# A change to a kernel

A Trainium2 kernel in raw Bass. Each change is traced through the code before it is run; then its result is given, and at the end why.

## The inputs

From the reference program:

~~~python
D_MODEL = 1024
BATCH = 1
SEQ = 1024
DEPTH = 1
DEC_BATCH = 8
DEC_SEQ = 1
PAST_LEN = 1024
PAGE_SIZE = 128
MIX_WIDTH = D_MODEL
HEAD_DIM = 64
CONV_A_WIDTH = MIX_WIDTH // 4
CONV_A_KERNEL = 31
H_DELTA = (3 * MIX_WIDTH) // (8 * HEAD_DIM)
H_FOX = (3 * MIX_WIDTH) // (8 * HEAD_DIM)
DELTA_WIDTH = H_DELTA * HEAD_DIM
FOX_WIDTH = H_FOX * HEAD_DIM
SHORT_CONV = 4
DELTA_CHUNK = 64
Q_BLOCK = 128
FORGET_BIAS_INIT = 2.0
D_FF = ((-(-8 * D_MODEL // 3) + 255) // 256) * 256
SPLITS = [
    CONV_A_WIDTH,
    2 * CONV_A_WIDTH,
    2 * CONV_A_WIDTH + 3 * DELTA_WIDTH,
    2 * CONV_A_WIDTH + 4 * DELTA_WIDTH,
    2 * CONV_A_WIDTH + 4 * DELTA_WIDTH + H_DELTA,
    2 * CONV_A_WIDTH + 4 * DELTA_WIDTH + 2 * H_DELTA,
    2 * CONV_A_WIDTH + 4 * DELTA_WIDTH + 2 * H_DELTA + 3 * FOX_WIDTH,
]
N_IN = SPLITS[-1] + H_FOX
kernel_name = 'hymba_conformer_gdn_fox_step'
~~~

The reference program's inputs, by name, type and shape:

~~~text
x_prompt: float32 [1, 1024, 1024]
x_sample: float32 [8, 1, 1024]
cache_k: float32 [1, 80, 128, 6, 64]
cache_v: float32 [1, 80, 128, 6, 64]
cache_logf: float32 [1, 80, 128, 6]
page_table: int32 [8, 8]
state_conv_a: float32 [1, 8, 30, 256]
state_conv_b: float32 [1, 8, 3, 1152]
state_delta: float32 [1, 8, 6, 64, 64]
w_in: float32 [1, 1024, 3218]
conv_a_w: float32 [1, 31, 256]
conv_a_b: float32 [1, 256]
ln_a_g: float32 [1, 256]
ln_a_b: float32 [1, 256]
conv_b_w: float32 [1, 4, 1152]
a_log: float32 [1, 6]
dt_bias: float32 [1, 6]
norm_b_g: float32 [1, 64]
f_bias: float32 [1, 6]
w_out: float32 [1, 1024, 1024]
g_pre_mix: float32 [1, 1024]
g_post_mix: float32 [1, 1024]
g_pre_ffn: float32 [1, 1024]
g_post_ffn: float32 [1, 1024]
w_gate: float32 [1, 1024, 2816]
w_up: float32 [1, 1024, 2816]
w_down: float32 [1, 2816, 1024]
~~~

## The kernel

This version passes the check below. Parts that the changes do not touch are left out, as marked.

~~~python
from contextlib import ExitStack
import concourse.bass as bass
import numpy as np
from concourse import mybir
F32 = mybir.dt.float32
F32R = mybir.dt.float32r
I32 = mybir.dt.int32
ALU = mybir.AluOpType
ACT = mybir.ActivationFunctionType
AX_X = mybir.AxisListType.X
P = 128
D = 1024
SEQ = 1024
NS = 8
T = SEQ + NS
KD = D // P
# ... lines 17 to 20 left out
HD = 64
H = 6
PAIRS = H // 2
DW = H * HD
# ... lines 25 to 29 left out
NC = SEQ // P
# ... lines 31 to 37 left out
NV = DW + 3 * H
FIRST_TILES = COL_BETA // P
QC_TILES = 2 * DW // P
NPROJ = FIRST_TILES + QC_TILES
T_A, T_GATE, T_QB, T_KB, T_VB, T_Z, T_QC, T_KC = 0, 2, 4, 7, 10, 13, 16, 19
# ... lines 43 to 52 left out
O_VTOK = O_CONST + 16640
O_PROJ = O_VTOK + 9 * NV * 4 + 24
O_H = O_PROJ + NPROJ * T * 4
O_W = O_H + 2 * KD * T * 4
O_END = 229344
COLS = KD * T * 4
# ... lines 59 to 72 left out
def semaphores(nc, ctx, *names):
    got = [nc.alloc_semaphore(n) for n in names]
    ctx.own.extend(got)
    return got
def constants(nc, m):
    off = O_CONST
# ... lines 79 to 114 left out
    at = nc.alloc_sbuf_tensor_at
# ... lines 116 to 121 left out
    off = past + 288
# ... lines 123 to 129 left out
def first_delta_tensors(nc, m):
    tile = [P, 2 * PAIRS, HD]
    size = 2 * PAIRS * HD * 4
    at = nc.alloc_sbuf_tensor_at
# ... lines 134 to 140 left out
    m.d_second_rows = at("d_second_rows", [P, 2, 2 * PAIRS, HD], F32, offset=O_PROJ + T_A * T * 4 + 3 * size)
    m.d_near = O_PROJ + T_A * T * 4 + 5 * size
    assert 5 * size <= (T_GATE - T_A) * T * 4
    m.d_far = O_W + 2 * size
    assert 2 * size <= 4096 and 2 * size <= T * 4
def output_weights(nc, m):
# ... lines 147 to 153 stand in the diff
    assert lo_at[3] + 4096 <= O_FOX
    m.o_hi = at("mo_o_hi", [P, KD, D], F32R, offset=far)
# ... lines 156 to 161 stand in the diff
    eng.dma_start(to, cache[0, bass.ds(page, 1)].rearrange("a t h d -> (a t) (h d)")).then_inc(signal, 16)
def load_pages(eng, m, cache, b, to, signal):
# ... lines 164 to 170 left out
def load_bias(eng, m, h, to, signal):
    line = m.c_dram[h * NC:(h + 1) * NC].rearrange("t p -> (t p)").unsqueeze(0)
    eng.dma_start(to[:], line.to_broadcast([P, SEQ])).then_inc(signal, 16)
class RowNorm:
    def __init__(self, nc, ctx, tag, off):
        at = nc.alloc_sbuf_tensor_at
        self.sums, self.mean, self.root, self.work = [
            at(f"{tag}_{t}", [P, NC + 1], F32, offset=off + n * 64) for n, t in enumerate(("sums", "mean", "root", "work"))]
        self.squared, self.with_eps, self.rooted, self.inverted, self.chain = semaphores(
            nc, ctx, *[f"{tag}_{n}" for n in ("squared", "with_eps", "rooted", "inverted", "chain")])
        self.steps = 0
    def square(self, act, src, junk, c, n):
        act.activation(junk, src, ACT.Square, accum_out=self.sums[0:n, c:c + 1]).then_inc(self.squared, 1)
# ... lines 184 to 207 left out
    def factor(self, c, n):
        return self.root[0:n, c:c + 1]
# ... lines 210 to 228 left out
        at = nc.alloc_sbuf_tensor_at
# ... lines 230 to 233 left out
def load_norm_rows(nc, m, h_hi, h_lo):
    with Phase(nc) as ctx:
        at = nc.alloc_sbuf_tensor_at
        tiles = NC + 1
        rows_of = lambda c: P if c < NC else NS
        tokens = lambda c: slice(c * P, c * P + rows_of(c))
        off = O_PROJ
# ... lines 241 to 254 left out
        ps = ctx.enter_context(nc.psum_tensor("ps_rows", [P, 4, 512], F32))
        (ident_in, g_in, const_in, params_in, gate_cols_in, w_hi_cut, w_lo_cut, scaled, turned, hi_done, lo_done, multiplied, copied,
         cleared, cols_turned, cols_done, warm, next_cut) = semaphores(
# ... lines 258 to 260 left out
        x_in = semaphores(nc, ctx, *[f"x_in{n}" for n in range(4)])
        w_in = semaphores(nc, ctx, *[f"wv_in{k}" for k in range(KD)])
        w = m.w_in[0].rearrange("(k p) n -> p k n", p=P)
        with nc.Block() as block:
            @block.sync
            def _(sp):
# ... lines 267 to 272 left out
                sp.dma_start(g_rows[:], m.g_pre_mix[0:1, :].to_broadcast([P, D])).then_inc(g_in, 16)
                sp.dma_start(m.ident[:], m.tables[0]).then_inc(ident_in, 16)
                sp.dma_start(raw[:, :, DW + H:NV], w[:, :, COL_BETA:COL_QC]).then_inc(gate_cols_in, 16)
                for k in range(KD):
                    sp.dma_start(raw[:, k, 0:DW + H], w[:, k, COL_VC:N_IN]).then_inc(w_in[k], 16)
# ... lines 278 to 314 left out
            def _(act):
                def square(c):
                    n = rows_of(c)
                    act.wait_ge(x_in[c % 4], 16 * (c // 4 + 1))
                    if c >= 3:
                        act.wait_ge(turned, c - 2)
                    norm.square(act, x[c % 4][0:n], xs[c % 3][0:n], c, n)
                    norm.take_root(act, c, c, n)
# ... lines 323 to 326 left out
                def copy_rows(c):
# ... lines 328 to 331 left out
                    act.copy(m.vtok[0:n, c], ps[0:n, c % 4, 0:NV]).then_inc(copied, 1)
# ... lines 333 to 437 left out
def project_and_convolve(nc, m, h_hi, h_lo, begun):
    with Phase(nc) as ctx:
        at = nc.alloc_sbuf_tensor_at
# ... lines 441 to 502 left out
        main = [ctx.enter_context(nc.psum_tensor(f"pc_main{s}", [P, NG, 512], F32)) for s in range(2)]
        side = [ctx.enter_context(nc.psum_tensor(f"pc_side{s}", [P, 512], F32)) for s in range(2)]
        (w_hi, w_lo, multiplied, act_out, conv_links, b_conv, b_raw, silu_done, squared, u_done, zeroed, a_conv,
         a_samples, b_samples, states_in, sum_rooted, sum_inverted, a_squared, a_eps, a_rooted,
         a_inverted, a_centred, a_scaled, filled, emptied_dve, emptied_act, chain, stored, a_stored, b_stored) = semaphores(
# ... lines 508 to 512 left out
        k_stored = semaphores(nc, ctx, *[f"pc_k_stored{b0}" for b0 in range(2)])
        args, exps, ones, logs, gates_done, later_summed, own_done, k_own_stored, gates_stored, inv_hi, head_cut = semaphores(
            nc, ctx, *["gt_" + n for n in ("args", "exps", "ones", "logs", "done", "later_summed", "own_done", "k_own_stored", "stored", "inv_hi", "head_cut")])
        cum_exps, beta_exp_done = semaphores(nc, ctx, "gt_cum_exps", "gt_beta_exp")
        (first_kept, first_argued, first_decayed, first_scaled, first_q_exp, first_qd, first_lower, first_qk, first_chosen,
         first_t_done) = semaphores(nc, ctx, *["d0_" + n for n in (
# ... lines 519 to 557 left out
        def wait_emptied(eng, n):
            count = len([i for i in range(n + 1) if on_dve(i) == on_dve(n)])
            eng.wait_ge(emptied_dve if on_dve(n) else emptied_act, count)
# ... lines 561 to 565 left out
        with nc.Block() as block:
            @block.sync
            def _(sp):
# ... lines 569 to 574 left out
                sp.dma_start(m.o_v_p[0, 0].rearrange("(c p) h d -> p c (h d)", p=P), m.vtok[:, 0:NC, 0:DW]).then_inc(
                    stored, 16)
                sp.dma_start(m.o_v_s[0, :, 0].rearrange("b h d -> b (h d)"), m.vtok[0:NS, NC, 0:DW]).then_inc(
# ... lines 578 to 638 left out
            def _(pe):
                def fill(n):
# ... lines 641 to 728 left out
                    elif kind == "c_sum":
# ... lines 730 to 732 left out
                        for t0 in range(1, NC):
                            last = pe.matmul(c_of(t0), m.ones[:], logf[:, 0:NC - t0], start=False, stop=(t0 == NC - 1),
                                             skip_group_check=True)
# ... lines 736 to 780 left out
            def _(act):
# ... lines 782 to 824 left out
                def conv_rows(g):
                    bank = empty("b_rows", g)
                    act.copy(b_rows[:, g * DW:(g + 1) * DW], bank[0:KB - 1 + NS, 0:DW]).then_inc(emptied_act, 1)
# ... lines 828 to 922 left out
            def _(dve):
# ... lines 924 to 950 left out
                def conv(s):
                    j = s - CONV[0]
                    ps, tile = main[s % 2], m.proj[:, T_QB + j]
# ... lines 954 to 959 left out
                    dve.tensor_copy(raw_b[:, j], ps[:, 2, SEQ - KB + 1 - 2 * TG:TG]).then_inc(b_raw, 1)
# ... lines 961 to 1137 left out
def delta_rule(nc, m):
    with Phase(nc) as ctx:
        at = nc.alloc_sbuf_tensor_at
# ... lines 1141 to 1168 left out
        ps = ctx.enter_context(nc.psum_tensor("dl_ps", [P, 8, 512], F32))
        heads = lambda b: ps[:, b, 0:W].rearrange("p (n t) -> p n t", n=2 * PAIRS)
        stage = (4, 5)
        update, out = 6, 7
# ... lines 1173 to 1180 left out
        (state_zero, keep_ready, qd_ready, diff_added, gram_done, rows_done, uw_done, ws_done, s_done,
         o_done, q_spread, q_exp_done, decay_done, u_copied, w_copied, o_copied, q_copied,
         beta_decayed, lt_done, qk_done, ke_done, kd_done, vb_done, v_new_done, s_added, keys_used,
         first_masked, tt_init, q_zeroed, q_high, q_low) = semaphores(nc, ctx, *["dl_" + n for n in names])
        slot_names = ("x_done", "tt_done", "x_copied", "t_added", "t_turned")
        x_done, tt_done, x_copied, t_added, t_turned = [
            semaphores(nc, ctx, *[f"dl_{n}{s}" for s in range(2)]) for n in slot_names]
        keys_in = semaphores(nc, ctx, *[f"dl_keys_in{p}" for p in range(3)])
        scored = semaphores(nc, ctx, *[f"dl_scored{p}" for p in range(3)])
# ... lines 1190 to 1195 left out
        with nc.Block() as block:
# ... lines 1197 to 1218 left out
            def _(act):
# ... lines 1220 to 1223 left out
                def copy_query(c):
# ... lines 1225 to 1227 left out
                    act.copy(q_rows[:], ps[:, 2 * (c % 2) + 1, 0:DW]).then_inc(q_copied, 1)
# ... lines 1229 to 1246 left out
                def copy_out(c):
                    act.wait_ge(o_done, 2 * c + 2)
                    act.copy(m.yT[:, 2:2 + PAIRS, c * P:(c + 1) * P].rearrange("p i (b t) -> p i b t", b=2),
                             ps[:, out, 0:W].rearrange("p (b i t) -> p i b t", b=2, i=PAIRS)).then_inc(o_copied, 1)
# ... lines 1251 to 1340 left out
            def _(dve):
# ... lines 1342 to 1378 left out
                def new_state(c, b):
                    n = 2 * c + b
                    dve.wait_ge(s_done, n + 1)
# ... lines 1382 to 1416 left out
                def decay_keys(c):
                    dve.wait_ge(rows_done, c + 1)
                    if c >= 2:
                        dve.wait_ge(s_done, 2 * (c - 2) + 2)
# ... lines 1421 to 1463 left out
            def _(pe):
# ... lines 1465 to 1529 left out
                def from_state(c, b):
# ... lines 1531 to 1543 left out
                    for i in range(PAIRS):
                        for e in range(2):
                            pe.matmul(heads(out)[half(e), b * PAIRS + i], m.state[half(e), i],
                                      qd[c % 4][half(e), b * PAIRS + i], start=(i == 0), stop=False,
                                      skip_group_check=True)
                def from_values(c, b):
# ... lines 1550 to 1554 left out
                    last.then_inc(s_done, 1)
                    for i in range(PAIRS):
                        for e in range(2):
                            last = pe.matmul(heads(out)[half(e), b * PAIRS + i], v_new[half(e), i],
                                             qk[c % 4][half(e), b * PAIRS + i], start=False, stop=True,
                                             skip_group_check=True)
# ... lines 1561 to 1600 left out
def attend(nc, m):
    with Phase(nc) as ctx:
        at = nc.alloc_sbuf_tensor_at
        off = O_H + KD * T * 4
        N = NS * H
        QUAD = NS // 2
        PARTS = (range(0, 3), range(3, 6), range(6, NPAGE))
        PIECES = [(s, r) for s in range(2) for r in range(len(PARTS))]
        ROOM = QUAD * len(PARTS[0])
# ... lines 1610 to 1621 left out
        U = len(units)
# ... lines 1623 to 1629 left out
        off = shared
# ... lines 1631 to 1638 left out
        off = O_TAIL_KV + 2 * SEQ * 4
# ... lines 1640 to 1643 left out
        assert off <= O_FOX - 2560, off
        off = O_FOX - 2560
        hl = [put(f"hl{s}", [P, 512], F32R) for s in range(2)]
        sq_last = put("sq_last", [P, PAIRS, P])
        assert off <= O_FOX + 2 * NS * NPAGE * H * 4, off
# ... lines 1649 to 1658 stand in the diff
        half = lambda e: slice(e * HD, (e + 1) * HD)
        flat = lambda t: t.rearrange("p b g h -> p (b g h)")
        last_chunk = slice(T - P, T)
        wide = lambda g: slice(g * 512, (g + 1) * 512)
        (s_done, masked, maxed, exp_done, filled, emptied_dve, emptied_act, pv_done, y_done, p_padded, sample_mixed,
         qkv_copied, inv_done) = semaphores(
             nc, ctx, *["at_" + n for n in (
                 "s_done", "masked", "maxed", "exp_done", "filled", "emptied_dve", "emptied_act", "pv_done", "y_done",
                 "p_padded", "sample_mixed", "qkv_copied", "inv_done")])
        (states_in, ab_ready, keys_ready, logf_added, peaked, diag_done, shifted, p_done, den_summed, dx_used, decayed,
         stored, squared, small_ready, rooted, inverted, hl_zeroed, hi_done, chain, topped, den_chain, gated) = semaphores(
             nc, ctx, *["as_" + n for n in (
                 "states_in", "ab_ready", "keys_ready", "logf_added", "peaked", "diag_done", "shifted", "p_done",
# ... lines 1672 to 1677 stand in the diff
        plan[0] = [("square", 0), ("peak",)]
        plan[1] = [("square", 1), ("top",), ("sums", 0)]
        plan[2] = [("square", 2), ("sums", 1)]
        plan[3] = [("sums", 2), ("den_sum",), ("values", 0, 0)]
        plan[4] = [("dx", 0), ("recip", 0, 1)]
        plan[5] = [("den",), ("dx", 1), ("tot", 0, 1)]
        plan[6] = [("dx", 2), ("fin", 0, 1)]
# ... lines 1685 to 1712 left out
        for u, (j, i) in enumerate(units):
            blocks = 2 * (i + 1)
# ... lines 1715 to 1733 left out
        def wait_filled(eng, what):
            eng.wait_ge(filled, place[what] + 1)
        def wait_emptied(eng, what):
            n = place[what]
            eng.wait_ge(emptied_act if by_act[n] else emptied_dve, sum(a == by_act[n] for a in by_act[:n + 1]))
        with nc.Block() as block:
            @block.sync
            def _(sp):
# ... lines 1742 to 1759 left out
                wait_filled(sp, ("values", 0, 0))
# ... lines 1761 to 1768 left out
                for e in range(2):
                    load_bias(sp, m, 4 + e, third_bias[e], bias_in[2])
# ... lines 1771 to 1779 stand in the diff
                    j, i = units[u]
                    if i == NC - 1:
# ... lines 1782 to 1787 left out
                def beside(what):
# ... lines 1789 to 1796 left out
                    elif what[0] == "norm":
# ... lines 1798 to 1800 left out
                        pool.tensor_tensor(part, part, m.proj[:, T_Z + i, wide(g)], ALU.mult).then_inc(gated, 1)
                    elif what[0] == "norm_last":
                        wait_emptied(pool, what)
                        part = m.yT[:, 2:2 + PAIRS, SEQ:T]
                        pool.tensor_tensor(part, part, m.proj[:, T_Z:T_Z + PAIRS, SEQ:T], ALU.mult).then_inc(gated, 1)
# ... lines 1806 to 1822 left out
            def _(pe):
                def scores(u):
# ... lines 1825 to 1828 left out
                    for b in range(0, n, 512):
                        w = min(512, n - b)
                        for e in range(2):
                            mm = pe.matmul(scores_of(e)[:, b:b + w], m.proj[half(e), T_QC + j, i * P:(i + 1) * P],
                                           m.proj[half(e), T_KC + j, b:b + w], start=True, stop=True)
                            if b + w == n:
                                mm.then_inc(s_done, 1)
                def fill(n):
# ... lines 1837 to 1840 left out
                    if kind == "turn":
                        u, b0, b1 = what[1:]
                        blocks = units[u][1] + 1
                        pe.wait_ge(exp_done, 2 * u + (b1 - 1) // blocks + 1)
# ... lines 1845 to 1924 left out
                    elif kind == "values":
# ... lines 1926 to 1931 left out
                        for k, g in enumerate(PARTS[r]):
                            for c in range(QUAD):
                                p0 = ((QUAD * s + c) * NPAGE + g) * H
                                last = pe.matmul(bank[c * 32:(c + 1) * 32, 0:DW], m.fs_p_wide[:, p0:p0 + 32],
                                                 sample_values[n % 2][:, c, k], start=(k == 0), stop=(k == len(PARTS[r]) - 1),
                                                 skip_group_check=True)
                    else:
                        wait_emptied(pe, ("values", what[1], len(PARTS) - 1))
# ... lines 1940 to 1942 left out
                def values(u):
# ... lines 1944 to 1948 left out
                    for b in range(i + 1):
                        for e in range(2):
                            last = pe.matmul(out[half(e)], m.vtok[:, b, j * P + e * HD:j * P + (e + 1) * HD],
# ... lines 1952 to 1957 stand in the diff
                for u in range(U):
                    if u + 1 < U:
                        scores(u + 1)
                    for n in of_step[u]:
# ... lines 1962 to 1970 stand in the diff
                if u == 0:
                    eng.wait_ge(qkv_copied, 1)
# ... lines 1973 to 1976 left out
            def _(act):
# ... lines 1978 to 2019 left out
                def beside(what):
# ... lines 2021 to 2024 left out
                    elif what[0] == "square":
                        act.wait_ge(qkv_copied, 1)
                        act.activation(sq[:, what[1]], m.yT[:, 2 + what[1], 0:SEQ], ACT.Square).then_inc(squared, 1)
                    elif what == ("o", 1):
                        wait_emptied(act, what)
                        act.wait_ge(p_done, 2)
                        act.activation(sq_last[:], m.yT[:, 2:2 + PAIRS, last_chunk], ACT.Square).then_inc(squared, 1)
# ... lines 2032 to 2034 left out
                act.copy(qkv[:], m.proj[:, T_QB:T_QB + 3 * PAIRS, SEQ:T]).then_inc(qkv_copied, 1)
# ... lines 2036 to 2041 left out
                for u in range(U):
                    mine = [n for n in of_step[u] if by_act[n] or items[n][0] in HL]
                    ahead = mine[:1], mine[1:2], mine[2:]
                    for k in range(3):
# ... lines 2046 to 2050 left out
                        if k < 2 and u + 1 < U:
                            exponents(u + 1, k)
                    for what in plan[u]:
                        beside(what)
                    if u == U - 4:
# ... lines 2056 to 2061 stand in the diff
                den_step = Chain(dve, den_chain)
                def shift(u, e):
                    j, i = units[u]
                    dve.wait_ge(s_done, 2 * u + e + 1)
# ... lines 2066 to 2071 left out
                def finish(u):
                    j, i = units[u]
                    dve.wait_ge(pv_done, u + 1)
                    dve.tensor_copy(m.yT[:, 5 + j, i * P:(i + 1) * P], out).then_inc(y_done, 1)
                def mix_samples():
                    mixed = Chain(dve, sample_mixed)
# ... lines 2078 to 2087 left out
                def empty(n):
# ... lines 2089 to 2112 left out
                    elif kind == "values":
                        wait_emptied(dve, ("values", what[1], what[2] - 1))
                        dve.tensor_tensor(rows[:], rows[:], bank[:, 0:DW], ALU.add).then_inc(emptied_dve, 1)
# ... lines 2116 to 2174 left out
                for u in range(U):
                    mine = [n for n in of_step[u] if not by_act[n]]
                    ahead = [], mine[:1], mine[1:]
                    for k in range(3):
                        for n in ahead[k]:
                            empty(n)
                        if k < 2 and u + 1 < U:
# ... lines 2182 to 2184 left out
                    if u >= 1:
                        finish(u - 1)
# ... lines 2187 to 2194 stand in the diff
def mix_and_feed(nc, m):
    with Phase(nc) as ctx:
        at = nc.alloc_sbuf_tensor_at
        tiles = NC + 1
        chunk_at = (NC,) + tuple(range(NC))
        rows_of = lambda c: P if c < NC else NS
        tokens = lambda c: slice(c * P, c * P + rows_of(c))
        rows_at = lambda p: rows_of(chunk_at[p])
        tokens_at = lambda p: tokens(chunk_at[p])
# ... lines 2204 to 2207 left out
        KH = KD // 2
        BLOCK = KH * TH * 4
        STAT = KH * P * 4
        near, next_to, mid, far = O_PROJ, O_PROJ + COLS, O_PROJ + 2 * COLS, O_H + COLS
        x = [at(f"mo_x{s}", [P, D], F32, offset=O_VTOK + s * 4096) for s in range(2)]
        mix_g = at("mo_mix_g", [P, D], F32, offset=O_VTOK + 8192)
        post = RowNorm(nc, ctx, "mo_post", O_VTOK + 12288)
# ... lines 2215 to 2223 stand in the diff
        low, high = slice(0, KH), slice(KH, KD)
        first, second = slice(0, TH), slice(TH, T)
        own_hi = at("h2_own_hi", [P, KD, TH], F32R, offset=next_to)
        own_lo = at("h2_own_lo", [P, KD, TH], F32R, offset=next_to + 2 * BLOCK)
        t1_hi, t3_hi, t4_hi, b22_hi, t2_hi, t2_lo = [
            at(f"h2_{n}", [P, KH, TH], F32R, offset=far + k * BLOCK)
            for k, n in enumerate(("t1_hi", "t3_hi", "t4_hi", "b22_hi", "t2_hi", "t2_lo"))]
# ... lines 2231 to 2234 left out
        raw = [at(f"ff_raw{s}", [P, 2, KD, P], F32, offset=o) for s, o in enumerate((O_CONST + 512, near + 8 * STAT))]
        w_hi = [at(f"ff_w_hi{s}", [P, KH, P], F32R, offset=near + 2 * s * STAT) for s in range(4)]
        w_lo = [at(f"ff_w_lo{s}", [P, KH, P], F32R, offset=near + (2 * s + 1) * STAT) for s in range(4)]
# ... lines 2238 to 2243 stand in the diff
        sums = [at(f"ff_sum{n}", [P, KH, P], F32, offset=mid + n * STAT) for n in range(4)]
        rest = [at(f"ff_rest{n}", quarter, F32, offset=mid + 8192 + n * 2080) for n in range(3)]
        early_sum = at("ff_early_sum", [P, KH, P], F32, offset=mid + 8192 + 2 * 2080)
        hid_at = (far + 6 * BLOCK, mid + 16384)
        hid = [at(f"ff_hid{s}", [P, 2, 2, 2, TQ], F32, offset=hid_at[s]) for s in range(2)]
        assert far + 6 * BLOCK + 8256 <= O_END and mid + 16384 + 8256 <= O_H and 512 + 8192 <= 9472
# ... lines 2250 to 2264 left out
        blocks = [[at(f"ff_a{n}_{k}", [P, KH * P], F32, offset=o) for k, o in enumerate(offsets)]
# ... lines 2266 to 2271 left out
        p_raw = [at(f"ff_p_raw{s}", [P, 260], F32, offset=o + 2048) for s, o in enumerate(p_at)]
        p_lo = [at(f"ff_p_lo{s}", [P, 260], F32R, offset=o + 2048) for s, o in enumerate(p_at)]
        acc = at("ff_acc", [P, KD, T], F32, offset=O_H)
        x1_at = [near + (10 + 2 * n) * 2048 for n in range(3)] + [mid + n * 4096 for n in range(4)] + [
            far + 6 * BLOCK + n * 4096 for n in range(2)]
        x1 = [at(f"ff_x1_{c}", [P, D], F32, offset=x1_at[c]) for c in range(tiles)]
# ... lines 2278 to 2288 stand in the diff
        tasks = [(0, 1), (1, 1), (0, 2), (1, 2), (0, 6), (0, 7), (0, 5), (1, 7), (0, 4), (0, 3), (1, 6), (1, 5), (1, 4),
                 (1, 3)] + [(u, n) for u in range(2, NF) for n in (1, 6, 2, 7, 5, 4, 3)]
        place = {task: q for q, task in enumerate(tasks)}
# ... lines 2292 to 2332 left out
        (mix_g_in, ff_g_in, y_hi_cut, y_lo_cut, mixed, scaled, x1_done, h_done, turned, h2_done,
         own_hi_cut, own_lo_cut, t13_done, tail_done, t2_done, t4_done, moving_hi, moving_lo, b22_lo_cut) = semaphores(
# ... lines 2335 to 2338 left out
        x_in = semaphores(nc, ctx, *[f"mo_x_in{s}" for s in range(2)])
        x1_stored = semaphores(nc, ctx, *[f"mo_x1_stored{s}" for s in range(2)])
        early_summed = nc.alloc_semaphore("ff_early_summed")
        (sum_ready, w_hi_cut, w_lo_cut, multiplied, s1_done, u2_done, u3_done, c11_gated, c11_hidden, c22_done, c21_done,
         c12_done, gated, hidden, step_hi, step_lo, down_done, added, end_turned, end_scaled, sums_set, summed_pool,
         summed_dve, stored, t_summed, t_stored, s3_done, s2_done, s1_sum_done, s4_done, last_hi_cut, last_lo_cut, copied,
         u3_summed, c22_summed) = semaphores(
# ... lines 2346 to 2351 left out
        w_in = semaphores(nc, ctx, "ff_w_in0", "ff_w_in1")
        hid_stored = semaphores(nc, ctx, "ff_hid_stored0", "ff_hid_stored1")
        step_in = semaphores(nc, ctx, *[f"ff_step_in{s}" for s in range(4)])
        block_in = semaphores(nc, ctx, *[f"ff_block_in{s}" for s in range(8)])
        pass_in = semaphores(nc, ctx, *[f"ff_pass_in{s}" for s in range(8)])
        x1_in = semaphores(nc, ctx, *[f"ff_x1_in{c}" for c in range(tiles)])
# ... lines 2358 to 2376 left out
        with nc.Block() as block:
            @block.sync
            def _(sp):
# ... lines 2380 to 2404 left out
                def load_step(j):
# ... lines 2406 to 2413 left out
                    if j >= WIDE:
                        q = (j - WIDE) % 8
                        sp.dma_start(p_raw[q][:, 0:width_of(j)], m.ops_dram[OPERAND[6], k, :, columns_of(j)]).then_inc(
# ... lines 2417 to 2423 stand in the diff
                load_x(1)
                load_w(0)
                load_w(1)
                for p in range(tiles):
                    sp.wait_ge(x1_done, p + 1)
                    sp.dma_start(m.x1_dram[tokens_at(p)], x[p % 2][0:rows_at(p)]).then_inc(x1_stored[p % 2], 16)
# ... lines 2430 to 2451 left out
                for j in range(2, STEPS):
# ... lines 2453 to 2459 left out
                    elif j == 45:
                        sp.dma_start(ff_g[:], m.g_post_ffn[0:1, :].to_broadcast([P, D])).then_inc(ff_g_in, 16)
# ... lines 2462 to 2480 left out
            def _(pool):
# ... lines 2482 to 2521 left out
                pool.wait_ge(mixed, tiles)
# ... lines 2523 to 2528 left out
                for u in range(NF):
# ... lines 2530 to 2532 left out
                    if u % 2 == 1:
                        i = u // 2
                        for n, (done, f, a) in enumerate(((c22_done, 1, 1), (c21_done, 1, 0), (c12_done, 0, 1))):
                            pool.wait_ge(done, u + 1)
                            pool.wait_ge(gated, 3 * i + n + 1)
# ... lines 2538 to 2547 left out
            def _(act):
                def cut_y(p):
# ... lines 2550 to 2556 stand in the diff
                    act.wait_ge(h2_done, p + 1)
                    act.copy(own_hi[:, :, cols], h2[:, :, cols]).then_inc(own_hi_cut, 1)
# ... lines 2559 to 2580 left out
                def gate_rest(u, n):
# ... lines 2582 to 2584 left out
                    act.activation(part, part, ACT.Silu).then_inc(gated, 1)
# ... lines 2586 to 2608 left out
                def square(t):
                    n = rows_of(end_order[t])
                    act.wait_ge(end_turned, t + 1)
                    if t >= 2:
                        act.wait_ge(end.squared, t - 1)
                    if t == LAST_TWO[1]:
                        act.wait_ge(end_scaled, t)
                    end.square(act, ps[0:n, end_banks(t)], halves(junk[t % 2][0:n]), end_order[t], n)
# ... lines 2617 to 2633 stand in the diff
                    act.wait_ge(x1_done, p + 1)
                    pre.square(act, x[p % 2][0:n], buf[p % 2][0:n], p, n)
# ... lines 2636 to 2639 left out
                    act.mul(buf[p % 2][0:n], x[p % 2][0:n], pre.factor(p, n)).then_inc(h_done, 1)
# ... lines 2641 to 2646 left out
                act.wait_ge(mixed, tiles)
# ... lines 2648 to 2700 left out
                square(8)
                c0, count, seen = batches[4]
                act.wait_ge(end.squared, seen)
                act.activation(end.root[:, c0:c0 + count], end.sums[:, c0:c0 + count], ACT.Sqrt, bias=end_eps[:],
                               scale=1.0 / D).then_inc(end.rooted, 1)
            @block.vector
# ... lines 2707 to 2715 stand in the diff
                    dve.tensor_tensor(h2[:, :, tokens_at(p)], columns(turn_banks(p))[:, :, 0:n],
                                      g2.unsqueeze(2).broadcast_to([P, KD, n]), ALU.mult).then_inc(h2_done, 1)
                def cut_own(p):
                    c = chunk_at[p]
                    cols = slice(c * P, min((c + 1) * P, TH))
# ... lines 2721 to 2810 left out
                def subtract_out(j, n):
# ... lines 2812 to 2814 left out
                    dve.tensor_tensor(part, part, ps[:, n, 0:width_of(j)], ALU.subtract).then_inc(added, 1)
# ... lines 2816 to 2853 left out
                def stats(batch):
# ... lines 2855 to 2857 left out
                    dve.wait_ge(end.inverted, batch + 1)
                    for t in range(seen - count, seen):
# ... lines 2860 to 2884 stand in the diff
                    if 2 <= p <= 6:
                        cut_own(p - 1)
# ... lines 2887 to 2889 left out
                dve.wait_ge(mixed, tiles)
# ... lines 2891 to 2970 left out
                sum_rows(LAST_TWO[0], slice(0, D))
                for part in range(2):
                    sum_rows(LAST_TWO[1], slice(part * 512, (part + 1) * 512))
            @block.tensor
# ... lines 2975 to 2987 stand in the diff
                                part = slice(s * 512, (s + 1) * 512)
                                last = pe.matmul(into[:, part], a, b[:, part], start=(step == 0 and i == 0),
                                                 stop=(step == KD - 1 and i == 2))
                    last.then_inc(mixed, 1)
                def turn(p):
                    n = rows_at(p)
# ... lines 2994 to 3041 left out
                def product(q):
# ... lines 3043 to 3047 left out
                    if u == 0 and n in (6, 7, 5, 4):
                        for g in range(2):
                            pe.wait_ge(moving_lo, 2 * (6, 7, 5, 4).index(n) + g + 1)
                            for k in range(KH):
                                for i, (a, b) in enumerate(((w_hi, hi), (w_hi, lo), (w_lo, hi))):
                                    last = pe.matmul(into[:, g], a[q % 4][:, k], b[:, k, g * TQ:(g + 1) * TQ],
                                                     start=(fresh and k == 0 and i == 0), stop=(k == KH - 1 and i == 2),
                                                     skip_group_check=True)
                        last.then_inc(multiplied, 1)
                        return
                    for k in range(KH):
                        for i, (a, b) in enumerate(((w_hi, hi), (w_hi, lo), (w_lo, hi))):
                            for g in range(2):
                                last = pe.matmul(into[:, g], a[q % 4][:, k], b[:, k, g * TQ:(g + 1) * TQ],
                                                 start=(fresh and k == 0 and i == 0), stop=(k == KH - 1 and i == 2),
                                                 skip_group_check=True)
# ... lines 3064 to 3089 left out
                def pass_step(j):
# ... lines 3091 to 3093 left out
                    for n in range(KH):
                        if k == 0:
                            wait_out(j, n)
                        for r, (w, h) in enumerate(((last_hi, p_hi), (last_hi, p_lo), (last_lo, p_hi))):
                            last = pe.matmul(ps[:, n, 0:width], w[k][:, n * P:(n + 1) * P], h[q][:, 0:width],
                                             start=(k == 0 and r == 0), stop=(k == pairs - 1 and r == 2),
                                             skip_group_check=True)
                        last.then_inc(down_done, 1)
                def end_turn(t):
# ... lines 3103 to 3111 left out
                    for k in range(KD):
                        last = pe.transpose(ps[0:n, end_banks(t)].rearrange("p b n -> p (b n)")[:, k * P:(k + 1) * P],
# ... lines 3114 to 3121 stand in the diff
                turn(tiles - 1)
                product(3)
# ... lines 3124 to 3142 left out
def program(nc, m):
    at = nc.alloc_sbuf_tensor_at
# ... lines 3145 to 3159 left out
    h_hi = at("h_hi", [P, KD, T], F32R, offset=O_H)
    h_lo = at("h_lo", [P, KD, T], F32R, offset=O_H + COLS)
    begun = load_norm_rows(nc, m, h_hi, h_lo)
    m.proj = at("proj", [P, NPROJ, T], F32, offset=O_PROJ)
# ... lines 3164 to 3171 stand in the diff
    t = np.zeros((14, P, P), np.float32)
    t[0] = row == col
# ... lines 3174 to 3230 left out
~~~

## The check

Each version is built for the chip and then run in the instruction-level simulator with its race detector on. The run must end, and the outputs must be finite and agree with the reference within bounds. A version can fail by a data race, a semaphore race, a deadlock, NaN or inf, wrong values, a read of memory that it has not written, or a refusal by the build. The simulator fills memory that was never written with NaN and refuses most reads of bytes that still belong to an earlier tile. The race detector takes semaphore waits and drains, with what follows from them, as order. Queue order serves between TensorE's matmuls and transposes, except in the row-tile case below; on another engine it does not order a compute instruction's write after an earlier compute instruction's read, whatever the distance. It also counts as data races, when nothing orders them, two engines on one PSUM bank and 32-partition quadrant, reads included; two matmuls from different row tiles of one tiling mode into one bank and quadrant; and two Pool instructions in which different Q7 cores both read or both write the same 16 partitions, the cores being counted from each operand's start partition. A wait on an engine's compute instruction covers its earlier compute instructions. Most reads of SBUF or PSUM bytes last written under another tensor's name are refused, padding included.

## Change 1, to the kernel above

~~~diff
--- before.py
+++ after.py
@@ -147,7 +147,8 @@
     at = nc.alloc_sbuf_tensor_at
     far = O_H + COLS
     mid = O_PROJ + 2 * COLS
-    m.o_first = (1, 2, 3, 0, 4, 5, 6, 7)
+    m.o_first = (1, 2, 3, 6, 0, 4, 5, 7)
+    m.o_early = m.o_first[0:4]
     in_first = 6
     lo_at = [far + KD * D * 4 + k * 4096 if k < in_first else mid + 16384 + (k - in_first) * 4096 for k in range(KD)]
     assert lo_at[in_first - 1] + 4096 <= O_END and lo_at[KD - 1] + 4096 <= O_H
@@ -156,6 +157,8 @@
     m.o_raw = [at(f"mo_o_raw{k}", [P, D], F32, offset=lo_at[k]) for k in range(KD)]
     m.o_lo = [at(f"mo_o_lo{k}", [P, D], F32R, offset=lo_at[k]) for k in range(KD)]
     m.o_in = [nc.alloc_semaphore(f"mo_o_in{k}") for k in range(KD)]
+    m.y_hi = [at(f"mo_y_hi{s}", [P, KD, P], F32R, offset=mid + s * 4096) for s in range(2)]
+    m.y_lo = at("mo_y_lo", [P, KD, T], F32R, offset=O_H)
     m.o_hi_cut, m.o_lo_cut = nc.alloc_semaphore("mo_o_hi_cut"), nc.alloc_semaphore("mo_o_lo_cut")
 def load_page(eng, m, cache, b, g, to, signal):
     page = eng.value_load(m.pages[0:1, b * NPAGE + g:b * NPAGE + g + 1], min_val=0, max_val=NPHYS - 1)
@@ -1649,10 +1652,16 @@
         assert 2 * ROOM * DW * 4 == 3 * KV_BYTES
         sample_values = [at(f"at_values{n}", [P, QUAD, len(PARTS[0]), DW], F32, offset=O_PROJ + n * ROOM * DW * 4)
                          for n in range(2)]
+        out_late = [k for k in range(KD) if k not in m.o_early]
+        out_raw = {k: m.o_raw[k] for k in m.o_early}
+        out_raw.update({k: at(f"at_out_raw{k}", [P, D], F32, offset=O_PROJ + n * 4096) for n, k in enumerate(out_late)})
+        assert len(out_late) * 4096 <= ROOM * DW * 4
+        OUT_ORDER = (1, 0, 2, 4, 3, 5, 6, 7)
+        QUARTER = D // 4
         sq = at("at_sq", [P, PAIRS, SEQ], F32, offset=O_PROJ + 2 * KV_BYTES)
         pt = [at(f"at_pt{s}", [P, 2 * NC, P], F32, offset=O_PROJ + 3 * KV_BYTES + s * 2 * NC * P * 4) for s in range(2)]
         assert 3 * KV_BYTES + 4 * NC * P * 4 <= T_Z * T * 4
-        ps = ctx.enter_context(nc.psum_tensor("at_ps", [P, 8, 512], F32))
+        ps = m.ps
         scores_of = lambda e: ps[:, 2 * e:2 * e + 2].rearrange("p b n -> p (b n)")
         bank_of = lambda n: ps[:, (4, 5, 7)[n % 3]]
         out = ps[:, 6, 0:P]
@@ -1672,6 +1681,9 @@
                  "den_summed", "dx_used", "decayed", "stored", "squared", "small_ready", "rooted", "inverted", "hl_zeroed",
                  "hi_done", "chain", "topped", "den_chain", "gated")])
         values_in = semaphores(nc, ctx, *[f"as_values_in{s}" for s in range(2)])
+        out_in = semaphores(nc, ctx, *[f"at_out_in{k}" for k in out_late])
+        out_landed = {**{k: m.o_in[k] for k in m.o_early}, **dict(zip(out_late, out_in))}
+        out_done, first_y_hi = semaphores(nc, ctx, "at_out_done", "at_first_y_hi")
         bias_in = [m.first_bias_in] + semaphores(nc, ctx, "at_bias_in1", "at_bias_in2")
         opening = [("v",), ("ab",)]
         plan = {u: [] for u in range(U)}
@@ -1771,9 +1783,12 @@
                 for n in range(3, len(PIECES)):
                     wait_filled(sp, ("values",) + PIECES[n - 2])
                     load_values(n)
+                wait_filled(sp, ("values", 1, 1))
+                sp.wait_ge(s_done, 4 * NC)
+                for k in (1, 0, 2, 4, 6, 5, 7):
+                    sp.dma_start(out_raw[k][:], m.w_out[0, k * P:(k + 1) * P]).then_inc(out_landed[k], 16)
                 wait_filled(sp, ("norm_last",))
-                for k in m.o_first[0:3]:
-                    sp.dma_start(m.o_raw[k][:], m.w_out[0, k * P:(k + 1) * P]).then_inc(m.o_in[k], 16)
+                sp.dma_start(out_raw[3][:], m.w_out[0, 3 * P:4 * P]).then_inc(out_landed[3], 16)
             @block.gpsimd
             def _(pool):
                 def masks(u):
@@ -1952,6 +1967,18 @@
                                              pt[u % 2][:, e * (i + 1) + b], start=(b == 0), stop=(b == i),
                                              skip_group_check=True)
                     last.then_inc(pv_done, 1)
+                def sample_out(blocks):
+                    for k in blocks:
+                        if k in (2, 3, 4):
+                            pe.wait_ge(gated, 2 * PAIRS + 1)
+                        elif k >= 5:
+                            pe.wait_ge(sample_mixed, 6)
+                        pe.wait_ge(out_landed[k], 16)
+                        for g in range(4):
+                            last = pe.matmul(ps[g * 32:g * 32 + NS, 3, 0:QUARTER], m.yT[:, k, SEQ:T],
+                                             out_raw[k][:, g * QUARTER:(g + 1) * QUARTER], start=(k == OUT_ORDER[0]),
+                                             stop=(k == OUT_ORDER[-1]), skip_group_check=True)
+                        last.then_inc(out_done, 1)
                 scores(0)
                 for n in range(len(opening)):
                     fill(n)
@@ -1962,9 +1989,12 @@
                         fill(n)
                     if u >= 1:
                         values(u - 1)
+                    if U - 4 <= u < U - 1:
+                        sample_out(((1, 0), (2, 4), (3,))[u - U + 4])
                 values(U - 1)
                 for n in last_items:
                     fill(n)
+                sample_out(OUT_ORDER[5:])
             def turned(eng, copy, n):
                 u, b0, b1 = items[n][1:]
                 wait_filled(eng, items[n])
@@ -2056,6 +2086,10 @@
                         k = m.o_first[0]
                         act.wait_ge(m.o_in[k], 16)
                         act.copy(m.o_hi[:, k], m.o_raw[k][:]).then_inc(m.o_hi_cut, 1)
+                    if u == U - 3:
+                        act.wait_ge(gated, PAIRS)
+                        wait_emptied(act, ("fin", 1, 0))
+                        act.copy(m.y_hi[1][:, 0:KD - 1], m.yT[:, 0:KD - 1, 0:P]).then_inc(first_y_hi, 1)
             @block.vector
             def _(dve):
                 step = Chain(dve, chain)
@@ -2187,8 +2221,13 @@
                     if u == U - 3:
                         k = m.o_first[0]
                         dve.wait_ge(m.o_hi_cut, 1)
+                        dve.wait_ge(out_done, 1)
                         dve.tensor_tensor(m.o_lo[k][:], m.o_raw[k][:], m.o_hi[:, k].bitcast(F32), ALU.subtract).then_inc(
                             m.o_lo_cut, 1)
+                    if u == U - 2:
+                        dve.wait_ge(first_y_hi, 1)
+                        dve.tensor_tensor(m.y_lo[:, 0:KD - 1, 0:P], m.yT[:, 0:KD - 1, 0:P],
+                                          m.y_hi[1][:, 0:KD - 1].bitcast(F32), ALU.subtract)
                 finish(U - 1)
                 for n in last_items:
                     empty(n)
@@ -2215,9 +2254,8 @@
         pre = RowNorm(nc, ctx, "mo_pre", O_VTOK + 12288 + 256)
         end = RowNorm(nc, ctx, "ff_end", O_VTOK + 12288 + 512)
         end_eps = at("ff_end_eps", [P, 1], F32, offset=O_VTOK + 12288 + 768)
-        y_hi = [at(f"mo_y_hi{s}", [P, KD, P], F32R, offset=mid + s * 4096) for s in range(2)]
+        y_hi, y_lo = m.y_hi, m.y_lo
         buf = [at(f"mo_buf{s}", [P, D], F32, offset=mid + 8192 + s * 4096) for s in range(2)]
-        y_lo = at("mo_y_lo", [P, KD, T], F32R, offset=O_H)
         h2 = at("h2", [P, KD, T], F32, offset=O_H)
         h2_lo = at("h2_lo", [P, KD, T], F32R, offset=O_H)
         o_hi, o_raw, o_lo, o_in, o_hi_cut, o_lo_cut = m.o_hi, m.o_raw, m.o_lo, m.o_in, m.o_hi_cut, m.o_lo_cut
@@ -2238,6 +2276,7 @@
         off = near + 8 * STAT + 8192
         quarter = [P, 2, TQ]
         s1 = [at(f"ff_s1_{s}", quarter, F32, offset=off + s * 2080) for s in range(2)]
+        sample_rows = at("mo_sample_rows", [NS, D], F32, offset=off)
         u2 = at("ff_u2", quarter, F32, offset=off + 2 * 2080)
         u3 = at("ff_u3", quarter, F32, offset=off + 3 * 2080)
         assert off + 4 * 2080 <= next_to
@@ -2278,11 +2317,12 @@
         scaled_rows = [at(f"ff_scaled{s}", [P, D], F32, offset=a21_at[2 * s]) for s in range(4)]
         junk = [at(f"ff_junk{s}", [P, D], F32, offset=o) for s, o in enumerate((a21_at[8], O_VTOK))]
         ff_g = at("ff_g", [P, D], F32, offset=O_VTOK + 4096)
-        ps = ctx.enter_context(nc.psum_tensor("mf_ps", [P, 8, 512], F32))
+        ps = m.ps
         bank = lambda b: ps[:, b]
         rows_banks = lambda p: slice(2, 4) if p % 2 == 0 else slice(0, 2)
         turn_banks = lambda p: slice(6, 8) if p % 2 == 0 and p < tiles - 1 else slice(4, 6)
         wide = lambda b, n: ps[0:n, b].rearrange("p b n -> p (b n)")
+        rows_out = lambda p: sample_rows[:] if p == 0 else wide(rows_banks(p), rows_at(p))
         halves = lambda t: t.rearrange("p (a n) -> p a n", a=2)
         columns = lambda b: ps[:, b].rearrange("p b (k t) -> p (b k) t", k=4)
         end_banks = lambda t: slice(4 + 2 * (t % 2), 6 + 2 * (t % 2))
@@ -2417,7 +2457,7 @@
                             pass_in[q], 16)
                         return
                     sp.dma_start(m_raw[s][:], m.ops_dram[OPERAND[j // pairs], k]).then_inc(step_in[s], 16)
-                for k in m.o_first[3:]:
+                for k in m.o_first[4:]:
                     sp.dma_start(o_raw[k][:], m.w_out[0, k * P:(k + 1) * P]).then_inc(o_in[k], 16)
                 sp.dma_start(mix_g[:], m.g_post_mix[0:1, :].to_broadcast([P, D])).then_inc(mix_g_in, 16)
                 load_x(0)
@@ -2550,7 +2590,8 @@
                     n = rows_at(p)
                     if p >= 2:
                         act.wait_ge(mixed, p - 1)
-                    act.copy(y_hi[p % 2][:, :, 0:n], m.yT[:, :, tokens_at(p)]).then_inc(y_hi_cut, 1)
+                    blocks = slice(KD - 1, KD) if p == 1 else slice(0, KD)
+                    act.copy(y_hi[p % 2][:, blocks, 0:n], m.yT[:, blocks, tokens_at(p)]).then_inc(y_hi_cut, 1)
                 def cut_own(p):
                     c = chunk_at[p]
                     cols = slice(c * P, min((c + 1) * P, TH))
@@ -2617,17 +2658,21 @@
                 def take_root(batch):
                     c0, count, _ = batches[batch]
                     end.take_root(act, batch, c0, P, count)
-                cut_y(0)
+                cut_y(1)
                 for k in m.o_first[1:]:
                     act.wait_ge(o_in[k], 16)
                     act.copy(o_hi[:, k], o_raw[k][:]).then_inc(o_hi_cut, 1)
-                cut_y(1)
+                    if k == m.o_early[-1]:
+                        for g in range(4):
+                            last = act.copy(sample_rows[:, g * 256:(g + 1) * 256], ps[g * 32:g * 32 + NS, 3, 0:256])
+                        last.then_inc(mixed, 1)
+                cut_y(2)
                 for p in range(tiles):
                     n = rows_at(p)
                     act.wait_ge(mixed, p + 1)
-                    post.square(act, wide(rows_banks(p), n), buf[p % 2][0:n], p, n)
+                    post.square(act, rows_out(p), buf[p % 2][0:n], p, n)
                     post.take_root(act, p, p, n)
-                    if p + 2 < tiles:
+                    if 3 <= p + 2 < tiles:
                         cut_y(p + 2)
                     if p == tiles - 1:
                         keep_first(0)
@@ -2707,9 +2752,10 @@
             def _(dve):
                 def cut_y(p):
                     n = rows_at(p)
-                    dve.wait_ge(y_hi_cut, p + 1)
-                    dve.tensor_tensor(y_lo[:, :, tokens_at(p)], m.yT[:, :, tokens_at(p)], y_hi[p % 2][:, :, 0:n].bitcast(F32),
-                                      ALU.subtract).then_inc(y_lo_cut, 1)
+                    blocks = slice(KD - 1, KD) if p == 1 else slice(0, KD)
+                    dve.wait_ge(y_hi_cut, p)
+                    dve.tensor_tensor(y_lo[:, blocks, tokens_at(p)], m.yT[:, blocks, tokens_at(p)],
+                                      y_hi[p % 2][:, blocks, 0:n].bitcast(F32), ALU.subtract).then_inc(y_lo_cut, 1)
                 def turn(p):
                     n = rows_at(p)
                     dve.wait_ge(turned, p + 1)
@@ -2860,25 +2906,25 @@
                         scale(t)
                 dve.memset(end.sums[:], 1.0).then_inc(sums_set, 1)
                 dve.memset(end_eps[:], RMS_EPS).then_inc(sums_set, 1)
-                cut_y(0)
+                cut_y(1)
                 for n, k in enumerate(m.o_first[1:], 1):
                     dve.wait_ge(o_hi_cut, n + 1)
                     dve.tensor_tensor(o_lo[k][:], o_raw[k][:], o_hi[:, k].bitcast(F32), ALU.subtract).then_inc(o_lo_cut, 1)
-                cut_y(1)
+                cut_y(2)
                 dve.wait_ge(mix_g_in, 16)
                 for p in range(tiles):
                     n = rows_at(p)
                     post.take_mean(dve, p, n)
                     post.invert(dve, p, p, n)
                     dve.wait_ge(post.inverted, p + 1)
-                    dve.scalar_tensor_tensor(out=buf[p % 2][0:n], in0=wide(rows_banks(p), n), scalar=post.factor(p, n),
+                    dve.scalar_tensor_tensor(out=buf[p % 2][0:n], in0=rows_out(p), scalar=post.factor(p, n),
                                              in1=mix_g[0:n], op0=ALU.mult, op1=ALU.mult).then_inc(scaled, 1)
                     dve.wait_ge(scaled, p + 1)
                     dve.wait_ge(x_in[p % 2], 16 * (p // 2 + 1))
                     dve.tensor_tensor(x[p % 2][0:n], x[p % 2][0:n], buf[p % 2][0:n], ALU.add).then_inc(x1_done, 1)
                     if p >= 1:
                         turn(p - 1)
-                    if p + 2 < tiles:
+                    if 3 <= p + 2 < tiles:
                         cut_y(p + 2)
                     pre.take_mean(dve, p, n)
                     pre.invert(dve, p, p, n)
@@ -2975,13 +3021,17 @@
             def _(pe):
                 def mix(p):
                     n = rows_at(p)
-                    pe.wait_ge(y_lo_cut, p + 1)
+                    if p >= 2:
+                        pe.wait_ge(y_lo_cut, p)
                     if p >= 2:
                         pe.wait_ge(scaled, p - 1)
                     into = wide(rows_banks(p), n)
                     for step, k in enumerate(m.o_first):
-                        if p == 0:
+                        if p == 1:
                             pe.wait_ge(o_lo_cut, step + 1)
+                        if p == 1 and step == KD - 1:
+                            pe.wait_ge(y_lo_cut, 1)
+                            pe.wait_ge(mixed, 1)
                         hi, lo = y_hi[p % 2][:, k, 0:n], y_lo[:, k, tokens_at(p)]
                         for i, (a, b) in enumerate(((hi, o_hi[:, k]), (hi, o_lo[k][:]), (lo, o_hi[:, k]))):
                             for s in range(2):
@@ -3114,8 +3164,8 @@
                                             acc[:, k, tokens(c)], m.ident[:])
                     last.then_inc(end_turned, 1)
                 for p in range(tiles):
-                    mix(p)
                     if p >= 1:
+                        mix(p)
                         turn(p - 1)
                 for q in range(3):
                     product(q)
@@ -3164,8 +3214,10 @@
     m.yT = at("yT", [P, KD, T], F32, offset=O_H)
     project_and_convolve(nc, m, h_hi, h_lo, begun)
     delta_rule(nc, m)
-    attend(nc, m)
-    mix_and_feed(nc, m)
+    with ExitStack() as both:
+        m.ps = both.enter_context(nc.psum_tensor("am_ps", [P, 8, 512], F32))
+        attend(nc, m)
+        mix_and_feed(nc, m)
 def tables():
     i = np.arange(P)
     row, col = i[:, None], i[None, :]
~~~

### Trace

1. Inventory in diff order.
- `output_weights`: `o_first` becomes (1,2,3,6,0,4,5,7), `o_early` is its first four, and `y_hi`/`y_lo` move onto `m`.
- `attend` tensors: `out_raw`, with four late blocks at `O_PROJ + n*4096`; `ps = m.ps`; semaphores `out_in`, `out_done`, `first_y_hi`.
- Sync queue: seven `w_out` loads move ahead of `norm_last`, and block 3 follows it.
- TensorE: `sample_out` into bank 3, columns 0:256, at partitions 0/32/64/96.
- ScalarE at U-3 writes `y_hi[1]` blocks 0..6. VectorE waits `out_done` at U-3 and writes `y_lo` chunk 0 at U-2.
- `mix_and_feed`: `sample_rows`, `rows_out`, loads from `o_first[4:]`, shifted `cut_y` counts, no `mix(0)`, and a `mixed` increment from ScalarE.
- `program`: one PSUM tensor spans both phases.

2. Space of the late raw blocks. `len(out_late)` is 4, so they take 16384 bytes. ROOM is 4*3 = 12, so one values buffer is 12*384*4 = 18432 bytes and the assert holds. PIECES are (0,0),(0,1),(0,2),(1,0),(1,1),(1,2), and `sample_values[n % 2]` puts (1,1), number 4, in buffer 0. Could a load overwrite values still being read? `wait_filled(sp, ("values", 1, 1))` waits on TensorE's last reader of buffer 0, and piece 5 uses buffer 1 at +18432. No overlap.

3. Block 6 is now loaded in `attend`. COLS is 33024, so `mid + 16384` is O_PROJ+82432 and ends at 86528. One `proj` tile is 4128 bytes: tile 19 ends at 82560 and tile 20 at 86688. The load covers the tail of K pair 0 and most of K pair 1. `sp.wait_ge(s_done, 4 * NC)` is 32, two per unit, hence 16 units. With pairs in order, those are every unit of pairs 0 and 1; pair 2 keeps its keys in tile 21. `units` is built out of sight, but that value fits pair order.

4. Raw blocks 1 and 2 used to wait for `norm_last`. They lie at O_H+69888 to 78080. Block 3 ends at or below O_FOX; it keeps the `norm_last` wait. Whether 1 and 2 meet another attend tensor depends on O_FOX, O_TAIL_KV and `shared`, all left out. This stays a residual risk.

5. Bank 3 against the scores. `scores_of(1)` is banks 2 and 3, and bank 3 is touched only when n > 512, so i >= 4. `sample_out` opens at u = U-4 = 20, after `scores(21)` and `values(19)`. If pair 2 runs with i descending, units 20..23 have n = 512, 384, 256, 128 and need only banks 0 and 2. Unit 19 (n = 640) did use bank 3. Are its readers finished? `values(19)` needs the transposed probabilities, which need `exp_done`, so ScalarE's reads and the VectorE shift before them are over. With i ascending, bank 3 would be hit; the definition of `units` is left out, yet the chosen step matches the descending order exactly.

6. Accumulation in bank 3. Block order is 1,0,2,4,3,5,6,7: `start` on 1, `stop` on 7, with each g in its own quadrant. The Trainium skill's PSUM page says a first matmul clears the bank only over the quadrants it writes, so four groups coexist. All contract 128 rows, hence one row tile. Output bases 0/32/64/96 with 8 columns are legal, and both operands are F32 from SBUF.

7. Deadlock around `sample_out`. At U-4 it waits for loads of 1 and 0, which need earlier TensorE fills and `s_done` 32, reached long before. At U-3, blocks 2 and 4 need `gated` 7 (six norms plus the last). ScalarE already waited at U-4 for `o_in[1]`, which in the old code came after `norm_last`, so that fill belongs early enough. VectorE at U-3 waits `out_done` 1, given at U-4; that wait protects `o_raw[1]` from the `o_lo[1]` write. No cycle is visible.

8. `y_hi[1]` in `attend`. Its bytes are O_PROJ+70144 to 74240: 32 bytes of tile 16 (sample columns of Q pair 0), then tile 17 (Q pair 1). Units of pair 2 use tile 18. The source is blocks 0..6, columns 0:128. Blocks 5 and 6 belong to pairs 0 and 1, whose `finish` calls come before unit 17 or so; reuse of bank 6 puts those finishes before later scores and exponents. Blocks 2..4 rest on `gated >= PAIRS`, enough if g=0 norms come first; that order is left out, as is the meaning of `("fin", 1, 0)`.

9. `y_lo` overlays `yT` in place. Does anyone later read `yT[:, 0:7, 0:128]` under the old name? `sample_out` reads SEQ:T, `sq_last` reads columns 904:1032, and the final `finish` writes block 7. In the next phase `cut_y(1)` takes `slice(KD - 1, KD)`, only block 7. The other eight chunks were not converted. The VectorE write has no increment, but later increments on that engine and the phase end follow it.

10. Counts in the mix phase. `cut_y(1)` gives `y_hi_cut` 1, and VectorE waits `y_hi_cut, p` = 1; for p=2 it waits 2; for p=8 it waits 8. `mix(p)` waits `y_lo_cut, p`. For p=1 the final step is block 7, guarded by `y_lo_cut` 1. `cut_y(3)` waits `mixed` 2, which is `mix(1)` finished with `y_hi[1]`. In the loops, `3 <= p + 2` skips p=0, whose chunk 2 is already cut. `o_lo_cut` waits run 1..8 in `o_first` order.

11. `mixed` now has two incrementers. ScalarE adds 1 after block 6; TensorE passes `pe.wait_ge(mixed, 1)` before the last matmuls of `mix(1)`, so its increment is always second. The total is 1+8 = 9 = tiles, and consumers waiting on `tiles` are satisfied.

12. Bank 3 readout and reuse. ScalarE copies four 8x256 pieces while `mix(1)` writes banks 0 and 1. `mix(2)` takes banks 2 and 3 only after `scaled` 1, which follows `mixed` 1. Column order g*256 matches the weight quarters. The copies move partitions 32g to 0, both bases being multiples of 32.

13. `sample_rows` starts at O_PROJ+24576; `raw[1]` ends exactly there. `s1` shares the bytes but is written from products issued after `mix(8)`, which waits `scaled` 7. ScalarE's own read waits `mixed` 1, covering all four copies. Block 6's `o_in` is reached in `attend`, and `o_first[4:]` loads only 0,4,5,7.

14. Weighing. No printed line fails. The riskiest new access is the bank 3 write at U-4, closed by `values(u - 1)` and by descending units; next are the earlier loads of raw blocks 1 and 2, then `sample_mixed` 6 for blocks 5..7. The forecast is a pass, with a data race as the main alternative.

Verdict before the run: it passes the check (chance of passing: 74 in 100).

### Result

The version passed the check.

## Why change 1 passed

A near version read memory that it had not written, or went out of bounds:

~~~text
RuntimeError: Attempt to read data for psum tensor mf_ps (id: 10) accessed memory that's potentially conflicting with
  - at_ps (line 1664, 
~~~

From that version to this one:

~~~diff
--- before.py
+++ after.py
@@ -1662,5 +1662,5 @@
         pt = [at(f"at_pt{s}", [P, 2 * NC, P], F32, offset=O_PROJ + 3 * KV_BYTES + s * 2 * NC * P * 4) for s in range(2)]
         assert 3 * KV_BYTES + 4 * NC * P * 4 <= T_Z * T * 4
-        ps = ctx.enter_context(nc.psum_tensor("at_ps", [P, 8, 512], F32))
+        ps = m.ps
         scores_of = lambda e: ps[:, 2 * e:2 * e + 2].rearrange("p b n -> p (b n)")
         bank_of = lambda n: ps[:, (4, 5, 7)[n % 3]]
@@ -2318,5 +2318,5 @@
         junk = [at(f"ff_junk{s}", [P, D], F32, offset=o) for s, o in enumerate((a21_at[8], O_VTOK))]
         ff_g = at("ff_g", [P, D], F32, offset=O_VTOK + 4096)
-        ps = ctx.enter_context(nc.psum_tensor("mf_ps", [P, 8, 512], F32))
+        ps = m.ps
         bank = lambda b: ps[:, b]
         rows_banks = lambda p: slice(2, 4) if p % 2 == 0 else slice(0, 2)
@@ -3215,6 +3215,8 @@
     project_and_convolve(nc, m, h_hi, h_lo, begun)
     delta_rule(nc, m)
-    attend(nc, m)
-    mix_and_feed(nc, m)
+    with ExitStack() as both:
+        m.ps = both.enter_context(nc.psum_tensor("am_ps", [P, 8, 512], F32))
+        attend(nc, m)
+        mix_and_feed(nc, m)
 def tables():
     i = np.arange(P)
~~~

The result in bank 3 crosses a phase boundary. In `attend`, `sample_out` writes `ps[g * 32:g * 32 + NS, 3, 0:QUARTER]`. In `mix_and_feed`, ScalarE reads `ps[g * 32:g * 32 + NS, 3, 0:256]` into `sample_rows`. The check's rule decides the case: most reads of bytes last written under another tensor's name are refused.

This version opens `am_ps` once around both calls, and both phases set `ps = m.ps`, so writer and reader share one name. In the near version each phase opened its own tensor. Its message says that a read of `mf_ps` met memory of `at_ps`. The message is cut off before any reader, so the `sample_rows` copy is only the likely one. It is the printed read of PSUM that the mix phase has not written. The earlier kernel also had two names, but there `mix(0)` wrote the sample rows in the mix phase before they were read.

The values survive because units 20 to 23 likely need no bank 3. In the mix phase, `mix(1)` uses banks 0 and 1, and `mix(2)` waits for `scaled` 1, which follows `mixed` 1 and so all four copies. The refusal is a matter of names. What a chip would do with the near version was not run.

The trace in hindsight. The forecast was right. The real risk was only half closed: step 1 lists that "one PSUM tensor spans both phases", yet step 12 follows bank 3 across the boundary without asking under which name it is read. One slip: step 10 says "p=0, whose chunk 2 is already cut"; the piece cut is position 2, and `chunk_at[2]` is chunk 1. The other counts recompute: 16 units, 16384 against 18432 bytes, `mixed` 9, offset 24576. Step 5 inferred descending units; steps 3, 4, 7 and 8 leaned on left-out orders and offsets. The pass clears these placements and waits for the simulator only.

To carry over. When a change leaves a PSUM result in one phase for the next to read, check that both phases use one tensor allocated around them, and that the next phase's writes to that bank wait for the read.
